# A change to a kernel

A Trainium2 kernel in raw Bass. Each change is traced through the code before it is run; then its result is given, and at the end why.

## The inputs

From the reference program:

~~~python
D_MODEL = 1024
BATCH = 1
SEQ = 1024
DEPTH = 1
DEC_BATCH = 8
DEC_SEQ = 8
PAST_LEN = 1024
PAGE_SIZE = 128
SB_HEADS = 8
SB_HEAD_DIM = 64
SB_WIDTH = SB_HEADS * SB_HEAD_DIM
Q_BLOCK = 128
SB_BIAS_INIT = -6.0
SSM_INNER = D_MODEL
SSM_HEAD_DIM = 64
SSM_HEADS = SSM_INNER // SSM_HEAD_DIM
SSM_GROUPS = 2
SSM_STATE = 128
CONV_WIDTH = 4
SSM_CHUNK = 128
CONV_DIM = SSM_INNER + 2 * SSM_GROUPS * SSM_STATE
PEER_HEADS = 8
PEER_KEYS = 128
PEER_EXPERTS = PEER_KEYS * PEER_KEYS
PEER_KEY_DIM = 256
PEER_TOPK = 16
PEER_TOKEN_BLOCK = 128
EPS = 1e-6
IN_SPLIT_SIZES = (SB_WIDTH, SB_WIDTH, SB_WIDTH, SSM_INNER, CONV_DIM, SSM_HEADS, D_MODEL, D_MODEL)
IN_PROJ_COLS = 3 * SB_WIDTH + SSM_INNER + CONV_DIM + SSM_HEADS + 2 * D_MODEL
kernel_name = 'hybrid_stickbreak_ssd_peer_decode_step'
~~~

The reference program's inputs, by name, type and shape:

~~~text
x_prompt: float32 [1, 1024, 1024]
x_sample: float32 [8, 8, 1024]
cache_k: float32 [1, 80, 128, 8, 64]
cache_v: float32 [1, 80, 128, 8, 64]
state_conv: float32 [1, 8, 3, 1536]
state_ssm: float32 [1, 8, 16, 64, 128]
page_table: int32 [8, 8]
c_prompt: float32 [1, 1024]
c_sample: float32 [8, 1024]
norm1_w: float32 [1, 1024]
norm2_w: float32 [1, 1024]
w_ada: float32 [1, 1024, 6144]
b_ada: float32 [1, 6144]
w_in: float32 [1, 1024, 6160]
sb_bias: float32 [1, 8]
conv_w: float32 [1, 4, 1536]
conv_b: float32 [1, 1536]
dt_bias: float32 [1, 16]
a_log: float32 [1, 16]
d_skip: float32 [1, 16]
ssm_norm_w: float32 [1, 1024]
w_br_attn: float32 [1, 512, 1024]
w_br_ssm: float32 [1, 1024, 1024]
w_out: float32 [1, 1024, 1024]
peer_w_query: float32 [1, 1024, 2048]
peer_keys1: float32 [1, 128, 128]
peer_keys2: float32 [1, 128, 128]
peer_u: float32 [1, 16384, 1024]
peer_v: float32 [1, 16384, 1024]
norm_f_w: float32 [1024]
~~~

## The kernel

This version passes the check below. Parts that the changes do not touch are left out, as marked.

~~~python
from contextlib import ExitStack, contextmanager
import numpy as np
import concourse.bass as bass
from concourse import mybir
ALU = mybir.AluOpType
ACT = mybir.ActivationFunctionType
AX = mybir.AxisListType
F32 = mybir.dt.float32
F16 = mybir.dt.float16
I32 = mybir.dt.int32
U32 = mybir.dt.uint32
P = 128
D = 1024
KC = D // P
# ... lines 15 to 34 left out
EH, TOPK, NK = 8, 16, 128
GRP = 4
NGRP = NK // GRP
# ... lines 38 to 42 left out
FULL = EH * TOPK
BLOCKS = 2
NROWS = BLOCKS * FULL
# ... lines 46 to 51 left out
LEAD, FIRST, TURN, TAIL = 8, 16, 32, 8
# ... lines 53 to 58 left out
NCH = 44
RING = 4
# ... lines 61 to 70 left out
    def __init__(self, eng, sem, passed=None):
        self.eng, self.sem, self.passed, self.base, self.n = eng, sem, passed, 0, 0
# ... lines 73 to 102 left out
    same = r // LS == q // LS
# ... lines 104 to 111 left out
def build(nc, a):
    with ExitStack() as top:
        taken = []
        def sem(name):
            taken.append(nc.alloc_semaphore(name=name))
            return taken[-1]
# ... lines 118 to 153 left out
        s["row_v"], s["row_u"] = keep("row_v", [P, NROWS], U32), keep("row_u", [P, NROWS], U32)
        s["row_gate"], s["row_coef"] = keep("row_gate", [P, NROWS]), keep("row_coef", [P, NROWS])
# ... lines 156 to 158 left out
                nc.sbuf_tensor("onehot_space", [P, 7 * SUB * NK], F16) as s["onehots"], \
# ... lines 160 to 180 left out
class Norm:
    def __init__(self, nc, sem, name, src, squares, s, psum, chunks=KC, rstd=None, splits=SPLITS):
# ... lines 183 to 197 left out
    def roots(self, act):
        for i, (t0, n) in enumerate(self.splits):
# ... lines 200 to 219 left out
    def vector(self, dve):
        for i, (t0, n) in enumerate(self.splits):
# ... lines 222 to 252 left out
class Sweep:
    def __init__(self, nc, ctx, sem, name, tops, ring, spare=()):
        self.tops, self.ring = tops, ring
# ... lines 256 to 264 left out
    def load_turn(self, eng, turn, per, k, src):
        if not isinstance(turn, int) or turn * per + k >= self.ring:
# ... lines 267 to 270 left out
    def vector(self, dve, turn, per, k, first=0):
# ... lines 272 to 274 left out
        out = self.tops[:, n:n + 1] if isinstance(n, int) else self.tops[:, bass.ds(n, 1)]
        dve.tensor_reduce(out, self.buf[k % self.ring], AX.X, ALU.max, apply_absolute_value=True).then_inc(self.swept, 1)
class Turned:
# ... lines 278 to 280 left out
        self.rows = ctx.enter_context(nc.sbuf_tensor(name + "_rows", [P, 2, D], F32))
# ... lines 282 to 288 left out
        at = k * self.FILLS + fill
# ... lines 290 to 298 left out
    def scalar(self, act, turn, per, k, fill, first=0):
        at, slot = k * self.FILLS + fill, k % 2
# ... lines 301 to 305 left out
        if fill == self.FILLS - 1:
            act.wait_ge(self.taken, turn * (per * self.FILLS) + at + 1 + len(self.banks))
            n = turn * per + (first + k)
            to = self.a["u_rows"][n] if isinstance(n, int) else self.a["u_rows"][bass.ds(n, 1)].rearrange(
# ... lines 310 to 358 left out
def product(pe, bank, left, right, first, last):
    for x, parts in ((0, (0, 1)), (1, (0,))):
        for q, (t0, n) in enumerate(SPLITS):
# ... lines 362 to 369 left out
def ada_phase(nc, a, s, sem):
# ... lines 371 to 373 left out
    with ExitStack() as ctx:
        ring = ctx.enter_context(nc.sbuf_tensor("ada_ring", [P, MOD_FIRST, KC, P], F32))
        cond = ctx.enter_context(nc.sbuf_tensor("cond", [P, KC, N], F32))
        rows = ctx.enter_context(nc.sbuf_tensor("mod_rows", [N, MOD_FIRST, P], F32))
# ... lines 378 to 382 left out
        x_in = [sem(f"x_in{k}") for k in range(2)]
# ... lines 384 to 389 left out
        with nc.Block() as block:
            @block.sync
            def _(sp):
# ... lines 393 to 400 left out
                for k in range(KC):
                    sp.dma_start(s["x"][:, k, :], a["x"][:, k, :]).then_inc(x_in[k * 2 // KC], 16)
# ... lines 403 to 406 left out
            def _(act):
                act.wait_ge(small_in, 48)
                act.activation(cond_act[:, :, :], cond[:, :, :], ACT.Silu).then_inc(cond_ready, 1)
                norm.scalar(act, x_in)
# ... lines 411 to 446 left out
def project_phase(nc, a, s, sem):
    TURNS = NCH // RING
    with ExitStack() as ctx:
        def sb(name, shape):
            return ctx.enter_context(nc.sbuf_tensor(name, shape, F32))
        ring, w_in = s["w_in"], s["w_in_loaded"]
# ... lines 453 to 491 left out
        with nc.Block() as block:
# ... lines 493 to 502 left out
            def _(sp):
# ... lines 504 to 506 left out
                with sp.Fori(1, TURNS) as i:
# ... lines 508 to 529 left out
            def _(pe):
                def turn(i, last, swept=None):
                    for u in range(RING):
# ... lines 533 to 535 left out
                        for k in range(KC):
                            if isinstance(i, int) and u == 0:
# ... lines 538 to 550 left out
                with pe.Fori(1, CH_X // RING) as i:
                    turn(i, False, i)
                with pe.Fori(CH_X // RING, CH_G // RING) as i:
                    turn(i, False)
                with pe.Fori(CH_G // RING, TURNS - 1) as i:
                    turn(i, False, i - LATE_SWEEP)
                turn(TURNS - 1, True, TURNS - 1 - LATE_SWEEP)
# ... lines 558 to 572 left out
            def _(act):
# ... lines 574 to 589 left out
                def take(i, func, row0, dest, swept, last=False):
                    for u in range(RING):
# ... lines 592 to 601 left out
                        for j, (t0, n) in enumerate(SPLITS):
# ... lines 603 to 617 left out
                with act.Fori(CH_Z // RING, CH_X // RING) as i:
# ... lines 619 to 621 left out
                with act.Fori(CH_X // RING, CH_G // RING) as i:
                    act.wait_ge(unit_ready, i + 1)
                    for u in range(RING):
                        b = u % 2
                        for j, (t0, n) in enumerate(SPLITS):
# ... lines 627 to 643 left out
                with act.Fori(CH_G // RING, TURNS - 1) as i:
                    take(i, ACT.Sigmoid, 0, a["proj"], i - LATE_SWEEP)
                take(TURNS - 1, ACT.Sigmoid, 0, a["proj"], TURNS - 1 - LATE_SWEEP, True)
# ... lines 647 to 652 left out
            def _(dve):
# ... lines 654 to 666 left out
                def take_scales(i):
                    scales.take(dve, link.link, i)
                    if isinstance(i, int) and i == 0:
# ... lines 670 to 729 left out
                def set_unit(i):
                    dve.wait_ge(banks_free, i * (RING * NS) + 2 * NS)
                    if isinstance(i, int) and i == 0:
# ... lines 733 to 749 left out
                with dve.Fori(0, n) as i, link.turns(i, n, PER):
                    turn(i + 1, swept=i + 1)
                n = (CH_G - CH_X) // RING
                with dve.Fori(0, n) as i, link.turns(i, n, PER + 6 * RING):
                    turn(i + CH_X // RING, lambda u: convolve(i * RING + u))
                n = TURNS - 1 - CH_G // RING
                with dve.Fori(0, n) as i, link.turns(i, n, PER):
                    turn(i + CH_G // RING, swept=i + CH_X // RING)
                set_unit(TURNS - 1)
# ... lines 759 to 771 left out
def attend_phase(nc, a, s, sem):
    with ExitStack() as ctx:
# ... lines 774 to 847 left out
        V_LOAD_AT = {step: k for k, step in enumerate((*range(1, 9), *range(13, 21)))}
        V_SWEEP_AT = {step: k for k, step in enumerate((*range(3, 11), *range(16, 24)))}
        assert len(V_LOAD_AT) == len(V_SWEEP_AT) == V_PASS and V_PASS % GRP == 0
        def rounds(eng, body):
            for u in range(2):
                body(0, u)
            with eng.Fori(1, HEADS // 2) as i:
                for u in range(2):
                    body(i, u)
        with nc.Block() as block:
            @block.sync
            def _(sp):
                def load_pages(c, part):
                    for q in range(part * NSEQ // 2, (part + 1) * NSEQ // 2):
                        for j in range(NPAGE):
                            at = q * NPAGE + j
                            page = sp.value_load(pages[0:1, at:at + 1], min_val=0, max_val=POOL - 1)
                            part_of = slice(c, c + 1) if isinstance(c, int) else bass.ds(c, 1)
                            src = a["cache_k"][bass.ds(page, 1), :, part_of, :].rearrange("o p c k -> (o p) (c k)")
                            sp.dma_start(kp[:, q, j, :], src).then_inc(k_in[part], 16)
                def load(h, u):
                    row = h * HD if isinstance(h, int) else bass.ds(h * HD, HD)
                    rows = slice(row, row + HD) if isinstance(h, int) else row
# ... lines 871 to 882 left out
                with sp.Fori(1, HEADS // 2) as i:
# ... lines 884 to 897 left out
            def _(pool):
                def fetch(h, u):
                    cols = bass.ds(h * HD, HD) if not isinstance(h, int) else slice(h * HD, h * HD + HD)
                    pool.tensor_copy(v[:, u, :, :], s["v_tok"][:, 0:TILES, cols]).then_inc(v_ready, 1)
                def fetch_pages(c, part):
                    cols = slice(c * P, (c + 1) * P) if isinstance(c, int) else bass.ds(c * P, P)
# ... lines 904 to 920 left out
                with pool.Fori(1, HEADS // 2) as i:
# ... lines 922 to 1065 left out
            def _(dve):
# ... lines 1067 to 1113 left out
                def sample(i, u, n):
                    if isinstance(i, int) and u == 0:
                        new_part(n)
                    z = zp[:, :].rearrange("p (j r) -> p j r", r=P)
                    at = SLOTS_OF_FIRST if isinstance(i, int) else SLOTS
# ... lines 1119 to 1122 left out
                    if step == at["soften"]:
                        dve.wait_ge(s_logged, i + 1)
                        if isinstance(i, int):
                            dve.wait_ge(new_ready, 2)
                        heads = slice(2 * i, 2 * i + 2) if isinstance(i, int) else bass.ds(i * 2, 2)
# ... lines 1128 to 1138 left out
                def head(i, u):
                    base = i * (2 * NSTEP) + u * NSTEP
                    bias = bias_v[:, u:u + 1]
                    dve.tensor_copy(bias, s["par"][:, bass.ds(i * 2 + (u + W_SB), 1)] if not isinstance(i, int) else
# ... lines 1143 to 1196 left out
                with dve.Fori(1, HEADS // 2) as i, link.turns(i - 1, HEADS // 2 - 1, per):
# ... lines 1198 to 1200 left out
            def _(act):
# ... lines 1202 to 1206 left out
                def keep_scores(i):
                    act.wait_ge(zp_done, i * 2 + 2)
                    at = slice(i, i + 1) if isinstance(i, int) else bass.ds(i, 1)
# ... lines 1210 to 1228 left out
                def take_past(i):
                    act.wait_ge(o_turned, i + 1)
                    at = slice(i, i + 1) if isinstance(i, int) else bass.ds(i, 1)
# ... lines 1232 to 1237 left out
                def sample(i, u, n):
                    first = isinstance(i, int) and u == 0
# ... lines 1240 to 1247 left out
                    at = SLOTS_OF_FIRST if isinstance(i, int) else SLOTS
# ... lines 1249 to 1257 left out
                def load_v(i, k):
                    g = i * (V_PASS // GRP) + k // GRP
                    src = a["v"][g, :, k % GRP, :] if isinstance(i, int) else a["v"][
                        bass.ds(g, 1), :, k % GRP, :].rearrange("o p d -> p (o d)")
                    v_sweep.load_turn(act, i, V_PASS, k, src)
                def head(i, u):
                    base = i * (2 * NSTEP) + u * NSTEP
                    bias = bias_a[:, u:u + 1]
                    act.copy(bias, s["par"][:, bass.ds(i * 2 + (u + W_SB), 1)] if not isinstance(i, int) else
# ... lines 1267 to 1300 left out
                    for half in range(2):
                        cols = slice(half * HALF, (half + 1) * HALF)
                        act.dma_start(a["o"][bass.ds(at, HD) if not isinstance(i, int) else slice(at, at + HD), cols],
# ... lines 1304 to 1306 left out
                rounds(act, head)
# ... lines 1308 to 1351 left out
        ring = sb("ada_rest", [P, RING, KC, P])
# ... lines 1353 to 1695 left out
def merge_phase(nc, a, s, sem):
    with ExitStack() as ctx:
# ... lines 1698 to 1727 left out
        with nc.Block() as block:
# ... lines 1729 to 1736 left out
            def _(sp):
# ... lines 1738 to 1746 left out
                with sp.Fori(1, KC // 2) as i:
# ... lines 1748 to 1753 left out
                with sp.Fori(1, KC // 2) as i:
# ... lines 1755 to 1758 left out
                sp.dma_start(a["x_mid"], x[:, :, :]).then_inc(x_out, 16)
                sp.wait_ge(x_out, 16)
            @block.tensor
            def _(pe):
# ... lines 1763 to 1767 left out
                with pe.Fori(0, KC // 2) as i:
                    for u in range(2):
                        pe.wait_ge(br_in[u], (i + 1) * 64)
                        for j, (t0, n) in enumerate(SPLITS):
# ... lines 1772 to 1778 left out
                        for j, (t0, n) in enumerate(SPLITS):
# ... lines 1780 to 1788 left out
                with pe.Fori(0, KC // 2) as i:
                    for u in range(2):
                        pe.wait_ge(out_in[u], (i + 1) * 16)
                        pe.wait_ge(mix_taken, i * 2 + u + 1)
                        for j, (t0, n) in enumerate(SPLITS):
# ... lines 1794 to 1801 left out
            def _(act):
# ... lines 1803 to 1807 left out
                with act.Fori(0, 2 * KC) as i:
# ... lines 1809 to 1815 left out
            def _(dve):
# ... lines 1817 to 1830 left out
                with dve.Fori(0, KC // 2) as i:
                    for u in range(2):
                        dve.wait_ge(br_in[u], (i + 1) * 64)
                        for j, (t0, n) in enumerate(SPLITS):
# ... lines 1835 to 1844 left out
                with dve.Fori(0, KC // 2) as i, link.turns(i, KC // 2, 2):
                    for u in range(2):
# ... lines 1847 to 1851 left out
                        src = [(t0, ps[:, u * NS + j, 0:min(n, SEQ - t0)]) for j, (t0, n) in enumerate(SPLITS)]
# ... lines 1853 to 1859 left out
def query_phase(nc, a, s, sem):
    with ExitStack() as ctx:
# ... lines 1862 to 1887 left out
        with nc.Block() as block:
# ... lines 1889 to 1913 left out
            def _(pe):
                def queries(c, beside=None):
# ... lines 1916 to 1920 left out
                    for q, (t0, n) in enumerate(SPLITS):
# ... lines 1922 to 1933 left out
                def scores(c):
                    pe.wait_ge(q_taken, 4 + (c + 1) * NS)
                    for b, (t0, t1) in enumerate(BANK):
# ... lines 1937 to 1951 left out
            def _(act):
                def take(c):
                    if c >= 2:
                        act.wait_ge(sc_done, (c - 1) * 3)
                    for q, (t0, n) in enumerate(SPLITS):
# ... lines 1957 to 1985 left out
            def _(dve):
                link = Chain(dve, chain)
                def take(c):
                    if c >= 2:
                        dve.wait_ge(sc_out[c % 2], 16 * (c // 2))
                    for b, (t0, t1) in enumerate(BANK):
# ... lines 1992 to 2072 left out
    def chunk(self, per=1, off=0, to=1):
        n = (self.n + off) // to * per
        return n if self.i is None else self.i * (TURN // to * per) + n
def dots_phase(nc, a, s, sem):
    with ExitStack() as ctx:
# ... lines 2078 to 2096 left out
        row_dot = sb("row_dot", [P, NROWS])
# ... lines 2098 to 2133 left out
        w_in, g_in = sem("first_w_in"), sem("first_g_in")
        v_hi, v_split, weighed, a_hi, a_split = (
# ... lines 2136 to 2140 left out
        TURNS = (NK - LEAD - FIRST - TAIL) // TURN
# ... lines 2142 to 2165 left out
        assert sum(ROWS_FIRST) + (DENSE - 1) * sum(ROWS_TURN) + sum(ROWS_TAIL) == NROWS, (
            sum(ROWS_FIRST), sum(ROWS_TURN), sum(ROWS_TAIL))
        with nc.Block() as block:
            @block.sync
            def _(sp):
# ... lines 2171 to 2183 left out
                with sp.Fori(0, TURNS) as i:
# ... lines 2185 to 2206 left out
                    sp.wait_ge(w_out[r], 16 * (NTB // 2 + 1))
                load_w(EARLY, NTB)
            @block.gpsimd
            def _(pool):
                for n in range(NROWS):
                    if n % FULL == 0:
                        pool.wait_ge(rows_kept, n // FULL + 1)
                    if n >= RR:
                        pool.wait_ge(row_dotted, n - RR + 1)
                    pool.indirect_dma_start(
                        row[n % RR], None, a["u_rows"].rearrange("n p d -> (n p) d"),
                        bass.IndirectOffsetOnAxis(s["row_u"][:, n:n + 1], axis=0)).then_inc(row_in[n % RR], 16)
            @block.tensor
            def _(pe):
                def turn_tokens():
                    for f in range(TOK_FILLS):
                        if f >= 2:
                            pe.wait_ge(tok_taken, f - 1)
                        t0 = TILE_AT[f // 2]
                        for j in range(4):
                            mm = pe.transpose(tok_ps(f)[:, j * P:(j + 1) * P], s["h"][:, f % 2 * 4 + j, t0:t0 + P],
                                              const[:, C_ID:C_ID + P])
                        mm.then_inc(tok_turned, 1)
                def weights(t, n):
                    b = n // 4
                    pe.wait_ge(left_ready, t * NSUB + b + 1)
                    pe.wait_ge(right_ready, t * NSUB + b + 2)
                    pe.wait_ge(w_taken, t * WG + n + 1)
                    for m in range(4):
                        k = (n % 4) * 4 + m
                        for x in range(2):
                            mm = pe.matmul(w_ps[:, n % 4, m * NK:(m + 1) * NK], left[:, b % 2, k // 2, :, k % 2],
                                           right[:, b % 2, x, k // 2, :, k % 2], start=(x == 0), stop=(x == 1))
                    mm.then_inc(w_done, 1)
                def turn(t):
                    pe.wait_ge(picked, BLOCKS + t + 1)
                    pe.wait_ge(kept, t + 1)
                    for e in range(3):
                        mm = pe.transpose(pick_ps[:, e * P:(e + 1) * P], pick[:, e, :],
                                          const[:, C_ID:C_ID + P])
                    mm.then_inc(turned, 1)
                def dots(at, beside=None):
                    pe.wait_ge(u_split, at.chunk(off=1))
                    for q, (t0, n) in enumerate(DSPLITS):
                        if at.i is not None or at.n > 0:
                            pe.wait_ge(gelu_done, at.chunk(ND, -1) + (q + 1))
                        for k in range(KC):
                            mm = triple(pe, ps[:, q, 0:n], lambda x: u16[:, x, at.n % 4, k, :],
                                        lambda y: h16[:, y, k, t0:t0 + n], k == 0, k == KC - 1)
                        mm.then_inc(dot_done, 1)
                        if beside:
                            beside(q)
                pe.sem_inc(w_done, 2 * 4)
                turn_tokens()
                for x in range(LEAD):
                    dots(lead(x))
                pe.wait_ge(tok_taken, TOK_FILLS)
                for x in range(FIRST):
                    if x == 4:
                        scales.turn(pe, 0)
# ... lines 2267 to 2273 stand in the diff
                            def beside(q):
                                if x == 0 and q == 0:
                                    turn(t)
                                for n in due(x, q):
                                    weights(t, n)
                            dots(body(i, y, x), beside)
                for x in range(TAIL):
                    def beside(q):
                        if x == 0 and q == 0:
                            turn(DENSE - 1)
                        for n in due_last(x, q):
                            weights(DENSE - 1, n)
                    dots(tail(x), beside)
            @block.scalar
            def _(act):
                def lead_part(at):
                    r = (at.n + 2) % 4
                    act.wait_ge(u_in[r], at.chunk(16, 2, 4) + 16)
                    if at.i is not None or at.n >= 2:
                        act.wait_ge(dot_done, at.chunk(ND, -1))
                    act.activation(u16[:, 0, r, :, :], u[:, r, :, :], ACT.Copy,
                                   scale=units[:, U_SCALE:U_SCALE + 1]).then_inc(u_hi, 1)
                def gelu(at, beside=None):
                    r = at.n % 2
                    if at.i is not None or at.n >= 2:
                        act.wait_ge(g_out[r], at.chunk(16, 0, 2))
                    for q, (t0, n) in enumerate(DSPLITS):
                        act.wait_ge(dot_done, at.chunk(ND) + (q + 1))
                        act.activation(gl[:, r, t0:t0 + n], ps[:, q, 0:n], ACT.Gelu_apprx_tanh,
                                       scale=units[:, DOT_UNIT:DOT_UNIT + 1]).then_inc(gelu_done, 1)
                        if beside:
                            beside(q)
                    act.wait_ge(gelu_done, at.chunk(ND) + ND)
                    act.dma_start(a["g"][at.chunk()], gl[:, r, :]).then_inc(g_out[r], 16)
                def exps(t):
                    act.wait_ge(val_ready, t + 1)
                    act.activation(pick[:, 2, :], pick[:, 2, :], ACT.Exp).then_inc(val_exp, 1)
                def places(t):
                    act.wait_ge(turned, t + 1)
                    act.wait_ge(right_ready, t * NSUB + 1)
                    act.copy(place[:, :, :], pick_ps[:, 0:2 * P].rearrange("p (e c) -> p e c", c=P)).then_inc(placed, 1)
                    act.activation(gate[:, 0, :], pick_ps[:, 2 * P:3 * P], ACT.Copy, scale=GATE_UP).then_inc(placed, 1)
                def weights(t, n):
                    r = (n // 8) % 2
                    if n % 8 == 0:
                        act.wait_ge(w_out[r], t * 32 + 16 * (n // 16 + 1))
                    act.wait_ge(w_done, t * WG + (n + 1 + 2 * 4))
                    k = (n % 8) * 4
                    act.activation(w_stage[:, r, :, k:k + 4].rearrange("p e t -> p t e"),
                                   w_ps[:, n % 4, :].rearrange("p (t e) -> p t e", e=NK), ACT.Copy,
                                   scale=1.0 / GATE_UP).then_inc(w_taken, 1)
                    if n % 8 == 7:
                        act.wait_ge(w_taken, t * WG + (n + 1 + 4))
                        act.dma_start(a["w"][t * 4 + n // 8], w_stage[:, r, :, :]).then_inc(w_out[r], 16)
                def lead_v(j):
                    act.wait_ge(v_in[j], 16)
                    if j < GRP - 1:
                        act.wait_ge(dot_done, (GROUP_AT + j + 1) * ND)
                    else:
# ... lines 2333 to 2335 left out
                def lead_a(j):
                    act.wait_ge(weighed, j + 1)
# ... lines 2338 to 2358 left out
                with act.Fori(0, TURNS) as i:
# ... lines 2360 to 2372 left out
                for x in range(TAIL):
# ... lines 2374 to 2389 left out
                    if x == TAIL - 2:
                        lead_v(1)
                        lead_v(GRP - 1)
                        act.wait_ge(row_dotted, NROWS)
                        act.activation(row_dot[:, :], row_dot[:, :], ACT.Gelu_apprx_tanh).then_inc(row_acted, 1)
            @block.vector
            def _(dve):
# ... lines 2397 to 2423 left out
                def select(t, piece):
# ... lines 2425 to 2461 left out
                    if piece == 10:
# ... lines 2463 to 2466 left out
                        for n, (by, op) in enumerate(((4, ALU.logical_shift_right), (15, ALU.bitwise_and),
# ... lines 2468 to 2552 left out
                rows = iter(range(NROWS))
# ... lines 2554 to 2604 left out
                def rest_v(at, j):
                    dve.wait_ge(v_hi, at + 1)
                    dve.scalar_tensor_tensor(group["v_part"](1, j), group["v"][:, j, :],
                                             units[:, V_SCALE:V_SCALE + 1], group["v_part"](0, j), ALU.mult,
                                             ALU.subtract).then_inc(v_split, 1)
                def weigh(j):
                    if j == 0:
                        dve.wait_ge(g_in, 16)
                        dve.wait_ge(w_in, 32)
                    x = group["w"][:, :, j, :]
                    dve.tensor_tensor(x, x, by_block(group["g"][:, j, :]), ALU.mult).then_inc(weighed, 1)
                def rest_a(j):
                    dve.wait_ge(a_hi, j + 1)
                    dve.scalar_tensor_tensor(by_block(group["a"][:, 1, j, :]), group["w"][:, :, j, :],
                                             units[:, A_SCALE:A_SCALE + 1], by_block(group["a"][:, 0, j, :]), ALU.mult,
                                             ALU.subtract).then_inc(a_split, 1)
                rest_v(0, 0)
                for j in range(GRP):
                    weigh(j)
                rest_v(1, 1)
                rest_v(2, GRP - 1)
                rest_v(3, 2)
                for j in range(GRP):
                    rest_a(j)
                dve.wait_ge(row_acted, 1)
                dve.tensor_tensor(s["row_coef"][:, :], row_dot[:, :], s["row_gate"][:, :], ALU.mult)
def sums_phase(nc, a, s, sem):
    with ExitStack() as ctx:
        def sb(name, shape, dt=F32):
            return ctx.enter_context(nc.sbuf_tensor(name, shape, dt))
        group = s["first"]
        w = [group["w"], sb("w_groups", [P, NTB, GRP, TB])]
        gl = group["g"]
        v = [group["v"], sb("v_group", [P, GRP, D])]
        v16_odd = sb("v_parts", [P, 2, GRP, D], F16)
        a16 = [group["a"], sb("act_parts", [P, 2, GRP, TD], F16)]
        def v_part(r, x, j):
            return v16_odd[:, x, j, :] if r else group["v_part"](x, j)
        RR = 5
        spare = sb("rows_in", [P, RR - 1, D])
        row = [s["rstd"][:, 0:D]] + [spare[:, r, :] for r in range(RR - 1)]
        sum_unit = sb("sum_unit", [P, 1])
        BANKS, HELD = 4, 4
        ps = ctx.enter_context(nc.psum_tensor("totals_ps", [P, BANKS + HELD, 512], F32))
        back_ps = ps[:, BANKS, :]
        row_in = [sem(f"row_in{r}") for r in range(RR)]
        row_added = sem("row_added")
        back_done, back_taken, held_taken = sem("back_done"), sem("back_taken"), sem("held_taken")
        w_in = [sem(f"wt_in{r}") for r in range(2)]
        v_in = [sem(f"v_in{r}") for r in range(2)]
        g_in = sem("g_in")
        weighed, a_hi, a_split, v_hi, v_split = (
            sem("weighed"), sem("a_hi"), sem("a_split"), sem("v_hi"), sem("v_split"))
        sum_done, sum_taken, chain = sem("sum_done"), sem("sum_taken"), sem("sums_chain")
        acc, units = s["acc"], s["units"]
        PER = KC * ND
        EVERY = PER // HELD
        MOVED = PER - HELD
        WORKED = NGRP - 2
        big = [s["h"][:, :, TD + x * P:TD + (x + 1) * P] for x in range(BLOCKS)]
# ... lines 2665 to 2671 stand in the diff
            sem("y_final"), sem("y_out"), sem("dense_gated"), sem("rows_gated"))
        squares_added, rows_squared, rows_folded = sem("squares_added"), sem("rows_squared"), sem("rows_folded")
        squares = s["onehots"][:, 0:6 * TD].bitcast(F32).rearrange("p (r t) -> p r t", t=TD)
        row_squares = s["onehots"][:, 2 * GRP * TD:4 * GRP * TD].bitcast(F32)[:, 0:KC * (SEQ - TD + TS)]
        row_squares = row_squares.rearrange("p (k t) -> p k t", k=KC)
        norm = Norm(nc, sem, "norm_f", acc, squares, s, ps[:, BANKS:BANKS + NS, :],
                    splits=((TD, T - TD), *DSPLITS))
        def square_of(k):
            return squares[:, 1 + (k + 1) % 2 if k else 0, :]
        x_slots = [s["u"][:, :, :, :].rearrange("p j k e -> p (j k e)"), s["scores"],
                   spare[:, :, :].rearrange("p r d -> p (r d)")]
        def x_of(k):
            return x_slots[k // 3][:, k % 3 * T:(k % 3 + 1) * T]
        def flat(x):
            return x.rearrange("p (b t) -> p b t", t=TB)
        def held(at):
            return at % EVERY == EVERY - 1
        def bank(at):
            return BANKS + at // EVERY if held(at) else (at - at // EVERY) % BANKS
        def rounds(eng, turn, first=0):
            for r in range(2 * first):
                turn(r, r % 2, r // 2)
            with eng.Fori(first, LOOPS) as i:
                for r in range(2):
                    turn(i * 2 + r, r, i)
            turn(LAST - 1, 0, LOOPS)
            turn(LAST, 1, LOOPS)
        with nc.Block() as block:
            @block.sync
            def _(sp):
                def load_v(g, r):
                    sp.dma_start(v[r][:, :, :], a["v"][g]).then_inc(v_in[r], 16)
                def load_w(g, r):
                    cols = slice(g * GRP, (g + 1) * GRP) if isinstance(g, int) else bass.ds(g * GRP, GRP)
                    sp.dma_start(w[r].rearrange("p b e t -> p b (e t)"),
                                 a["w"][:, :, cols, :].rearrange("b p e t -> p b (e t)")).then_inc(w_in[r], 16)
                def load_g(g):
                    cols = slice(g * GRP, (g + 1) * GRP) if isinstance(g, int) else bass.ds(g * GRP, GRP)
                    sp.dma_start(gl[:, :, :], a["g"][cols, :, :].rearrange("e p t -> p e t")).then_inc(g_in, 16)
# ... lines 2711 to 2716 stand in the diff
                    for k in range(KC):
                        if k == 0:
# ... lines 2719 to 2732 stand in the diff
                        return
                    sp.wait_ge(v_split, g * GRP + GRP)
                    load_v(g + 2, r)
                    sp.wait_ge(a_split, g * GRP + GRP)
                    load_w(g + 2, r)
                rounds(sp, turn)
                for k in range(KC):
                    sp.wait_ge(y_ready, k + 1)
                    sp.dma_start(a["y_out"][:, k, :], acc[:, k, :]).then_inc(y_out, 16)
                sp.wait_ge(y_out, 16 * KC)
            @block.tensor
            def _(pe):
                def back(b):
                    pe.wait_ge(row_added, 1 + FULL * (b // 2 + 1))
                    if b > 0:
                        pe.wait_ge(back_taken, b)
                    else:
                        pe.wait_ge(held_taken, 1)
                    const = s["const"]
                    for n in range(4):
                        k = b % 2 * 4 + n
                        mm = pe.transpose(back_ps[:, n * P:(n + 1) * P], big[b // 2][:, k, :], const[:, C_ID:C_ID + P])
                    mm.then_inc(back_done, 1)
                def total(g, r, i):
                    pe.wait_ge(v_split, g * GRP + GRP)
                    pe.wait_ge(a_split, g * GRP + GRP)
                    for m in range(KC):
                        for q, (t0, n) in enumerate(DSPLITS):
                            at = m * ND + q
                            if not held(at):
                                pe.wait_ge(sum_taken, g * MOVED + at - at // EVERY + 1)
                            begins = not held(at) or isinstance(g, int) and g == 0
                            ends = not held(at) or isinstance(g, int) and g == LAST
                            for j in range(GRP):
                                mm = triple(pe, ps[:, bank(at), 0:n],
                                            lambda x: v_part(r, x, j)[:, m * P:(m + 1) * P],
                                            lambda y: a16[r][:, y, j, t0:t0 + n], begins and j == 0,
                                            ends and j == GRP - 1)
                            mm.then_inc(sum_done, 1)
                            if isinstance(g, int) and g == LAST and m in (2, 3):
                                back(m * ND - 4 + q)
                pe.sem_inc(sum_done, PER)
                rounds(pe, total, 1)
                pe.wait_ge(back_taken, BACKS)
                pe.wait_ge(held_taken, NS)
                ones = s["const"][:, C_ONE:C_ONE + P]
                pe.wait_ge(rows_folded, 2)
                for k in range(2):
                    mm = pe.matmul(norm.psum[:, 0, 0:T - TD], ones, row_squares[:, k, :], start=(k == 0),
                                   stop=(k == 1))
                mm.then_inc(norm.summed, 1)
                for k in (0, *range(DVE_ADDS + 1, KC)):
                    if k == 0:
                        pe.wait_ge(squares_added, DVE_ADDS)
                    else:
                        pe.wait_ge(norm.squared, k + 1)
                    for q, (t0, n) in enumerate(DSPLITS):
                        mm = pe.matmul(norm.psum[:, 1 + q, 0:n], ones, square_of(k)[:, t0:t0 + n], start=(k == 0),
                                       stop=(k == KC - 1))
                        if k == KC - 1:
                            mm.then_inc(norm.summed, 1)
            @block.scalar
            def _(act):
                def lead_v(r, j):
                    act.activation(v_part(r, 0, j), v[r][:, j, :], ACT.Copy,
                                   scale=units[:, V_SCALE:V_SCALE + 1]).then_inc(v_hi, 1)
                def lead_a(g, r, j):
                    act.wait_ge(weighed, g * GRP + j + 1)
                    act.activation(flat(a16[r][:, 0, j, :]), w[r][:, :, j, :], ACT.Copy,
# ... lines 2802 to 2809 left out
                def turn(g, r, i):
                    if not isinstance(g, int) or g < LAST:
# ... lines 2812 to 2816 left out
                rounds(act, turn)
                def take_back(b):
                    act.wait_ge(back_done, b + 1)
                    x = back_ps.rearrange("p (k t) -> p k t", t=P)
                    k = slice(b % 2 * 4, (b % 2 + 1) * 4)
                    act.copy(big[b // 2][:, k, :], x).then_inc(back_taken, 1)
                def square(k):
                    act.wait_ge(dense_gated, k + 1)
                    if k > 2:
                        act.wait_ge(squares_added, k - 2)
                    act.activation(square_of(k), acc[:, k, 0:TD], ACT.Square).then_inc(norm.squared, 1)
                act.wait_ge(weighed, NGRP * GRP)
                square(0)
                square(1)
                take_back(0)
                take_back(1)
                square(2)
                take_back(2)
                take_back(3)
                square(3)
                act.wait_ge(rows_gated, 1)
                act.wait_ge(sum_done, NGRP * PER)
                act.activation(row_squares, acc[:, :, TD:T], ACT.Square).then_inc(rows_squared, 1)
                for k in range(4, KC):
                    square(k)
                norm.roots(act)
            @block.vector
            def _(dve):
                link = Chain(dve, chain)
                def weigh(g, r, i, js):
                    for j in js:
                        if j == 0:
                            dve.wait_ge(w_in[r], i * 16 + 16)
                            dve.wait_ge(g_in, g * 16)
                        x = w[r][:, :, j, :]
                        dve.tensor_tensor(x, x, flat(gl[:, j, :]), ALU.mult).then_inc(weighed, 1)
                def rest_v(g, r, js):
                    for j in js:
                        dve.wait_ge(v_hi, g * GRP + j + 1)
                        dve.scalar_tensor_tensor(v_part(r, 1, j), v[r][:, j, :], units[:, V_SCALE:V_SCALE + 1],
                                                 v_part(r, 0, j), ALU.mult, ALU.subtract).then_inc(v_split, 1)
                def rest_a(g, r, js):
                    for j in js:
                        dve.wait_ge(a_hi, g * GRP + j + 1)
                        dve.scalar_tensor_tensor(flat(a16[r][:, 1, j, :]), w[r][:, :, j, :],
                                                 units[:, A_SCALE:A_SCALE + 1], flat(a16[r][:, 0, j, :]),
                                                 ALU.mult, ALU.subtract).then_inc(a_split, 1)
                def add(g, m):
                    for q, (t0, n) in enumerate(DSPLITS):
                        at = m * ND + q
                        if held(at) and g < LAST:
                            continue
                        dve.wait_ge(sum_done, (g + 1) * PER + at + 1)
                        x = acc[:, m, t0:t0 + n]
                        if g == 0 or held(at):
                            ins = dve.tensor_scalar(x, ps[:, bank(at), 0:n], sum_unit[:, :], None, ALU.mult)
                        else:
                            ins = dve.scalar_tensor_tensor(x, ps[:, bank(at), 0:n], sum_unit[:, :], x, ALU.mult,
                                                           ALU.add)
                        ins.then_inc(held_taken if held(at) else sum_taken, 1)
                def add_row(n):
                    dve.wait_ge(row_in[n % RR], 16 * (n // RR + 1))
                    dve.wait_ge(row_added, n + 1)
# ... lines 2880 to 2889 stand in the diff
                        rest_v(n, o, range(GRP))
                    if m == KC // 2 + 2:
                        rest_a(n, o, range(GRP))
# ... lines 2893 to 2903 stand in the diff
                                add_row(x)
                        if more:
                            if m < 2:
                                weigh(n, o, k, (2 * m, 2 * m + 1))
                            elif m < 4:
                                rest_v(n, o, (2 * m - 4, 2 * m - 3))
                            elif m < 6:
                                rest_a(n, o, (2 * m - 8, 2 * m - 7))
                        add(g, m)
                        if g == LAST:
                            gated(m)
                            if m == ROWS_GATED:
                                gated_rows()
                            if 1 < m < 2 + DVE_ADDS:
# ... lines 2918 to 2924 stand in the diff
                    dve.scalar_tensor_tensor(to, to, s["mod"][:, 5 * KC + k, 0:1], x_of(k)[:, 0:TD], ALU.mult,
# ... lines 2926 to 2931 stand in the diff
                    for k in range(KC):
                        to = acc[:, k, TD:SEQ]
                        dve.scalar_tensor_tensor(to, to, s["mod"][:, 5 * KC + k, 0:1], x_of(k)[:, TD:SEQ],
                                                 ALU.mult, ALU.add)
                    link.wait(link.base + link.n)
                    for k in range(KC):
                        to = acc[:, k, SEQ:T]
                        ins = dve.tensor_tensor(to, to, x_of(k)[:, SEQ:T], ALU.add)
                    ins.then_inc(rows_gated, 1)
                def add_squares(k):
                    dve.wait_ge(norm.squared, k + 1)
                    if k > 1:
                        dve.wait_ge(squares_added, k - 1)
                    total = square_of(0)
                    dve.tensor_tensor(total, total, square_of(k), ALU.add).then_inc(squares_added, 1)
                for done in (weighed, v_split, a_split):
                    dve.sem_inc(done, GRP)
                dve.sem_inc(sum_taken, BANKS)
                link.mark(dve.tensor_tensor(sum_unit[:, :], units[:, A_UNIT:A_UNIT + 1],
                                            units[:, V_UNIT:V_UNIT + 1], ALU.mult))
                link.link(dve.memset(acc[:, :, TD:T], 0.0))
                dve.sem_inc(row_added, 1)
                for g in range(NGRP):
                    turn(g, g % 2, g // 2)
                norm.vector(dve)
                for k in range(KC):
                    x = acc[:, k, :]
                    dve.scalar_tensor_tensor(x, x, s["par"][:, W_NF + k:W_NF + k + 1], s["rstd"][:, :], ALU.mult,
                                             ALU.mult).then_inc(y_ready, 1)
            @block.gpsimd
# ... lines 2962 to 2967 stand in the diff
                    pool.indirect_dma_start(
                        row[n % RR], None, a["v"].rearrange("g p j d -> (g p j) d"),
                        bass.IndirectOffsetOnAxis(s["row_v"][:, n:n + 1], axis=0)).then_inc(row_in[n % RR], 16)
                for n in range(NROWS):
                    fetch_row(n)
                pool.wait_ge(rows_squared, 1)
                for i, n in enumerate((4, 2)):
                    if i > 0:
                        pool.wait_ge(rows_folded, i)
                    to = row_squares[:, 0:n, :]
                    pool.tensor_tensor(to, to, row_squares[:, n:2 * n, :], ALU.add).then_inc(rows_folded, 1)
OUTS = {
    "y_out": (P, KC, T), "k_out": (4, P, T), "v_out": (T, AW), "conv_out": (P, 12, 1 + NSEQ, CW - 1),
    "ssm_out": (1 + NSEQ, NST, D),
}
def chunked(w):
    k, m = w.shape
    return w.reshape(k // P, P, m // P, P).transpose(2, 1, 0, 3)
def channels(v):
    return v.reshape(-1, P).T
def wide(v):
    return np.broadcast_to(v[None, :], (P, v.size))
def laid_out(i):
    x = np.concatenate([i["x_prompt"][0], i["x_sample"].reshape(TS, D)])
    c = np.concatenate([i["c_prompt"], i["c_sample"]])
    w = i["w_in"][0]
    ends = np.cumsum([0, AW, AW, AW, D, CONV, SH, D, D])
    q, k, v, z, xbc, dt, ga, gs = (w[:, ends[n]:ends[n + 1]] for n in range(8))
    par = np.concatenate([
        channels(i["norm1_w"][0]), channels(i["norm2_w"][0]), channels(i["norm_f_w"]),
        channels(i["ssm_norm_w"][0]), channels(np.repeat(i["d_skip"][0], SP_)), channels(i["b_ada"][0]),
        wide(i["sb_bias"][0]), channels(i["conv_b"][0]),
        i["conv_w"][0].reshape(CW, 12, P).transpose(2, 1, 0).reshape(P, 12 * CW),
        wide(i["dt_bias"][0]), wide(i["a_log"][0]),
    ], axis=1)
    return {
        "const": constants(),
        "par": par,
        "x": x.T.reshape(KC, P, T).transpose(1, 0, 2),
        "cond": c.T.reshape(KC, P, 1 + NSEQ).transpose(1, 0, 2),
        "w_ada": chunked(i["w_ada"][0]),
        "w_in": chunked(np.concatenate([q, k, z, xbc, ga, gs], axis=1)),
        "w_v": v.reshape(KC, P, AW).transpose(1, 0, 2),
        "w_dt": dt.reshape(KC, P, SH).transpose(1, 0, 2),
        "state_conv": i["state_conv"][0].reshape(NSEQ, CW - 1, 12, P).transpose(3, 2, 0, 1),
        "state_ssm": i["state_ssm"][0].reshape(NSEQ, D, NST).transpose(0, 2, 1),
        "pages": i["page_table"].reshape(1, NSEQ * NPAGE),
        "cache_k": i["cache_k"][0].reshape(POOL, PAGE, 4, P).transpose(0, 3, 2, 1),
        "cache_v": i["cache_v"][0].reshape(POOL, PAGE, AW),
        "w_attn": chunked(i["w_br_attn"][0]),
        "w_ssm": chunked(i["w_br_ssm"][0]),
        "w_out": chunked(i["w_out"][0]),
        "w_query": chunked(i["peer_w_query"][0]),
        "keys": np.stack([i["peer_keys1"][0].T, i["peer_keys2"][0].T], axis=1),
        "u": i["peer_u"][0].reshape(NK, NK, KC, P).transpose(1, 3, 2, 0),
        "v": i["peer_v"][0].reshape(NK, NGRP, GRP, D).transpose(1, 0, 2, 3),
    }
SCRATCH = {"proj": (NCH, P, T), "o": (AW, T), "x_mid": (P, KC, T), "w": (NTB, P, NK, TB)}
def kernel(**inputs):
    import concourse.bacc as bacc
# ... lines 3028 to 3051 left out
~~~

## The check

Each version is built for the chip and then run in the instruction-level simulator with its race detector on. The run must end, and the outputs must be finite and agree with the reference within bounds. A version can fail by a data race, a semaphore race, a deadlock, NaN or inf, wrong values, a read of memory that it has not written, or a refusal by the build. The simulator fills memory that was never written with NaN and refuses most reads of bytes that still belong to an earlier tile.

## Change 1, to the kernel above

~~~diff
--- before.py
+++ after.py
@@ -2267,7 +2267,7 @@
                     if x == 6:
                         scales.spread_out(pe, 0)
                     dots(first(x))
-                with pe.Fori(0, TURNS) as i:
+                for i in range(TURNS):
                     for y in range(2):
                         for x in range(HALF_TURN):
                             t = i * 2 + y
@@ -2665,7 +2665,8 @@
         BACKS = BLOCKS * 2
         LAST = NGRP - 1
         LOOPS = (NGRP - 2) // 2
-        x_in = sem("x_in2")
+        x_in, x_late_in = sem("x_in2"), sem("x_late_in")
+        X_LATE = 6
         ROWS_GATED = 3
         DVE_ADDS = 5
         y_ready, y_out, dense_gated, rows_gated = (
@@ -2711,6 +2712,8 @@
                 sp.sem_inc(w_in[0], 16)
                 for r in range(2):
                     sp.wait_ge(s["g_out"][r], 16 * NK // 2)
+                sp.wait_ge(weighed, GRP)
+                load_g(1)
                 load_w(1, 1)
                 load_v(1, 1)
                 def load_x():
@@ -2719,14 +2722,17 @@
                             sp.wait_ge(v_split, LAST * GRP)
                         if k == 3:
                             sp.wait_ge(a_split, LAST * GRP)
-                        if k == 6:
+                        if k == X_LATE:
                             sp.wait_ge(row_added, 1 + NROWS)
-                        sp.dma_start(x_of(k), a["x_mid"][:, k, :]).then_inc(x_in, 16)
+                        sp.dma_start(x_of(k), a["x_mid"][:, k, :]).then_inc(x_in if k < X_LATE else x_late_in, 16)
                 def turn(g, r, i):
                     if isinstance(g, int) and g == LAST:
                         return
-                    sp.wait_ge(weighed, g * GRP + GRP)
-                    load_g(g + 1)
+                    if isinstance(g, int) and g == 0:
+                        sp.wait_ge(weighed, 2 * GRP)
+                    else:
+                        sp.wait_ge(weighed, g * GRP + GRP)
+                        load_g(g + 1)
                     if isinstance(g, int) and g == LAST - 1:
                         load_x()
                     if isinstance(g, int):
@@ -2880,10 +2886,7 @@
                     to, x = big[n // FULL], row[n % RR].rearrange("p (k d) -> p k d", d=P)
                     dve.scalar_tensor_tensor(to, x, s["row_coef"][:, n:n + 1], to, ALU.mult,
                                              ALU.add).then_inc(row_added, 1)
-                def first_turn(m, rows, n, o, k):
-                    for at, x in enumerate(rows):
-                        if 2 + at * (KC - 2) // len(rows) == m:
-                            add_row(x)
+                def first_turn(m, n, o, k):
                     if m == KC // 2:
                         weigh(n, o, k, range(GRP))
                     if m == KC // 2 + 1:
@@ -2893,11 +2896,11 @@
                 def turn(g, r, i):
                     more = g < LAST
                     n, o, k = g + 1, 1 - r, i + r
-                    rows = range(NROWS * g // WORKED, NROWS * (g + 1) // WORKED) if g < WORKED else ()
+                    rows = range(NROWS * (g - 1) // WORKED, NROWS * g // WORKED) if 0 < g <= WORKED else ()
                     for m in range(KC):
                         if g == 0:
                             add(g, m)
-                            first_turn(m, rows, n, o, k)
+                            first_turn(m, n, o, k)
                             continue
                         for at, x in enumerate(rows):
                             if at * KC // len(rows) == m:
@@ -2918,7 +2921,9 @@
                                 add_squares(m - 1)
                 def gated(k):
                     if k == 0:
-                        dve.wait_ge(x_in, 16 * KC)
+                        dve.wait_ge(x_in, 16 * X_LATE)
+                    if k == X_LATE:
+                        dve.wait_ge(x_late_in, 16 * (KC - X_LATE))
                     dve.wait_ge(held_taken, (k + 1) // 2)
                     dve.wait_ge(sum_taken, BANKS + LAST * MOVED + (k + 1) * ND - (k + 1) // 2)
                     to = acc[:, k, 0:TD]
@@ -2926,6 +2931,7 @@
                                              ALU.add).then_inc(dense_gated, 1)
                 def gated_rows():
                     dve.wait_ge(back_taken, BACKS)
+                    dve.wait_ge(x_late_in, 16 * (KC - X_LATE))
                     own = acc[:, :, SEQ:T].rearrange("p k (q l) -> p k q l", l=LS)
                     gate = s["mod"][:, 5 * KC:6 * KC, 1:].unsqueeze(3).to_broadcast([P, KC, NSEQ, LS])
                     link.mark(dve.tensor_tensor(own, own, gate, ALU.mult))
@@ -2962,6 +2968,7 @@
             def _(pool):
                 for r in range(2):
                     pool.wait_ge(s["g_out"][r], 16 * NK // 2)
+                pool.wait_ge(weighed, 2 * GRP)
                 def fetch_row(n):
                     if n >= RR:
                         pool.wait_ge(row_added, n - RR + 1 + 1)
~~~

### Trace

1. Hunks in order.
- PE in `dots_phase`: `pe.Fori(0, TURNS)` becomes `for i in range(TURNS)`. Touches `t`, `body(i, y, x)` and the wait values.
- New semaphore `x_late_in` and constant `X_LATE = 6`.
- SP prologue of `sums_phase`: adds `sp.wait_ge(weighed, GRP)` and `load_g(1)`. Touches `gl`, `g_in`, `weighed`.
- `load_x`: chunks 6 and 7 now increment `x_late_in` instead of `x_in`.
- SP `turn`: an int `g == 0` only waits `weighed >= 8`; every other turn waits and calls `load_g(g + 1)`.
- DVE `first_turn`: no rows in turn 0. The row schedule is shifted to `0 < g <= WORKED`.
- DVE `gated` and `gated_rows`: split waits on `x_in` and `x_late_in`.
- Pool: adds `pool.wait_ge(weighed, 2 * GRP)` before the row fetches.

2. Unrolled PE loop. TURNS = (128-8-16-8)/32 = 3, so i is 0, 1, 2 as plain ints. Does any helper treat an int differently? `chunk` tests `self.i is None`, and `i * (TURN // to * per) + n` takes ints: i = 1 adds 32 chunks, i = 2 adds 64. `dots` tests `at.i is not None or at.n > 0`, which still holds for i = 0. `weights(t, n)` forms `t * WG + n + 1` and `turn(t)` forms `BLOCKS + t + 1`, with t from 0 to 5. `beside` is called inside the same iteration, so its closure sees the current x and t. `body` and `due` are left out, but the printed uses of i are plain arithmetic. The semaphore values match those of the loop with registers. Closed on the printed lines.

3. Shifted rows on DVE. NGRP = 128/4 = 32, LAST = 31, WORKED = 30, NROWS = 256. g = 1 gives range(0, 8); g = 15 gives range(119, 128); g = 30 gives range(247, 256). All 256 rows are covered, in order. `back` needs `row_added` 129 and 257; it runs in PE's group 31, and the last DVE row is in turn 30. For g = 30 `more` is still true, so the weighing of group 31 proceeds. No row is lost.

4. Pool wait. `weighed` gets 4 from `dve.sem_inc(done, GRP)`, then 4 more when DVE weighs group 1 in turn 0 at m = 4. Could Pool and DVE wait on each other? Turn 0 no longer calls `add_row`, so it does not need Pool. DVE's first row wait is in turn 1, after `weighed` has reached 8. No cycle here.

5. X loads. x_in gets 6 x 16 = 96, and `gated(0)` waits for 96. `x_late_in` gets 2 x 16 = 32, and `gated_rows` at m = 3 waits for 32. Chunks 6 and 7 sit in `x_slots[2]`, which is `spare`. Their loads wait for `row_added >= 257`, so the last row has been read. Both semaphores are waited only at the whole count. `gated_rows` reads all x_of(k) after `gated(3)` and after its own wait, therefore after both waits. SP reaches `load_x` in turn LAST-1 = 30 and blocks there at k = 6 until DVE's turn 30 ends; the `load_g(31)` that DVE needs for that turn is issued before `load_x`. Closed.

6. G loads, first trip. After the prologue's `sp.wait_ge(weighed, GRP)`, met by the initial 4, `load_g(1)` issues `sp.dma_start(gl[:, :, :], ...).then_inc(g_in, 16)`. `load_w(1, 1)` and `load_v(1, 1)` follow. Then `rounds(sp, turn)` runs. Which g does turn 0 receive? The call passes no `first`, so it is 0: `for r in range(2 * first)` is empty, and trip 0 is inside `with eng.Fori(first, LOOPS) as i`, as `turn(i * 2 + r, r, i)`. There i is a loop register value, not an int. The file itself separates the cases with `isinstance(g, int)`, for instance `bass.ds(g * GRP, GRP)` in `load_g`. Also `if isinstance(g, int): return` comes before the `load_v(g + 2, r)` calls, which only works if the loop's g is not an int.

7. So is the new branch `if isinstance(g, int) and g == 0` ever taken by SP? The only int values reaching SP's `turn` are LAST - 1 = 30 and LAST = 31. The branch is dead. Trip i = 0, r = 0 takes the else arm: `sp.wait_ge(weighed, g * GRP + GRP)` is 4, already met, and `load_g(g + 1)` is `load_g(1)` a second time.

8. What orders the two `load_g(1)` DMAs? Both write all of `gl` and increment `g_in`. SP has no wait on `g_in`, and the `weighed >= 4` test adds nothing between them. The Trainium skill, on DMA, says that two DMAs through one engine or queue are not ordered in their writes and that only the completion semaphore orders them. That is a write against a write on the same bytes of `gl`, with nothing between, on every schedule.

9. Consequences for DVE. `weigh(1, ...)` waits `dve.wait_ge(g_in, g * 16)`, i.e. 16. Two DMAs in flight now add 32 to that semaphore, so 16 may be made from parts of both, and the second load may write `gl` while `tensor_tensor(x, x, flat(gl[:, j, :]), ...)` reads it. The bytes are the same for group 1. For group 2 the wait is 32, which the duplicate already supplies: DVE may multiply group 2's weights by group 1's `gl` while SP's `load_g(2)`, issued at `weighed >= 8`, writes it. A middle trip, g = 15, waits 240 while 16 loads can already have been issued, so the count remains one load ahead until the end.

10. Order of the faults. DVE gets to `weigh(1)` only at m = 4 of turn 0, after five `add` calls that wait on PE's sums. SP issues the second `load_g(1)` right after two other DMA issues. The overlapping writes to `gl` are therefore met before the wait on `g_in` that different increments can meet; wrong values would come later still. The duplicated load needs no special timing.

11. Forecast: the version should fail. The first fault is a data race on `gl` between the prologue's `load_g(1)` and the loop's `load_g(g + 1)` at g = 0, from a guard that tests for an int where the loop gives a register. The semaphore race on `g_in` is the near second; stale `gl` values for group 2 onward are third. The other hunks close.

Verdict before the run: it fails with a data race (chance of passing: 4 in 100).

### Result

The version failed with a data race.

~~~text
RaceCondition: Single-core race (core 0)
WRITE(onehot_space) without proper synchronization with prior op WRITE(onehot_space) that updates g_in to 16, but this WRITE only waited on g_in >= 0 since its last clear or decrement (1 increments before that are not counted). Both are SDMA packets (numbered per (queue, engine) ring, over the whole run, in the order their producers registered them): prior is packets on HWDGE queue of SP (qSPDynamicHW) engines 0,1,2,3,4,5,6,7,8,9,10,11,12,13,14,15 (#589 on engine 0); current is packets on HWDGE queue of SP (qSPDynamicHW) engines 0,1,2,3,4,5,6,7,8,9,10,11,12,13,14,15 (#592 on engine 0): same ri [cut]
Prior Instruction I-31660 :  SP DMACopy wait:S[weighed]>=4 out=[dt.float32@onehot_space_set:[[7168, 128], [832, 4], [1, 832]]] in=[dt.float32@tmp_g_set+425984:[[832, 128], [106496, 4], [1, 832]]] queue=qSPDynamicHW mode=Copy oob_is_err=True cce_op=AluOpType.bypass single_packet=False ant_dge_precooked=True  update:S[g_in]+=16
Current Instruction I-31683 :  SP DMACopy out=[dt.float32@onehot_space_set:[[7168, 128], [832, 4], [1, 832]], R64[SP_bcreg0_lo:SP_bcreg0_hi]] in=[dt.float32@tmp_g_set:R[SP_tmp_31681][[832, 128], [106496, 4], [1, 832]], R64[SP_bcreg0_lo:SP_bcreg0_hi]] queue=qSPDynamicHW mode=Copy oob_is_err=True cce_op=AluOpType.bypass single_packet=False ant_dge_precooked=True  update:S[g_in]+=16
~~~

## Trying a fix

Steps 6 to 8 found this: I-31660, waiting for weighed at 4, is the prologue's load_g(1); I-31683, with a register source, is the loop's repeat. SP must receive g = 0 as an int, and the int turns 0 and 1 must still load v and w.

~~~diff
--- before.py
+++ after.py
@@ -2736,5 +2736,4 @@
                     if isinstance(g, int) and g == LAST - 1:
                         load_x()
-                    if isinstance(g, int):
                         return
                     sp.wait_ge(v_split, g * GRP + GRP)
@@ -2742,5 +2741,5 @@
                     sp.wait_ge(a_split, g * GRP + GRP)
                     load_w(g + 2, r)
-                rounds(sp, turn)
+                rounds(sp, turn, 1)
                 for k in range(KC):
                     sp.wait_ge(y_ready, k + 1)
~~~

With first = 1, turn 0 takes the guarded arm and turn 1 issues load_g(2) after weighed reaches 8; each later load likewise follows the weighing of the group before, so g_in holds one load per group. Turns 0 and 1 still fetch v and w for groups 2 and 3, and turn 30 alone returns early. The wait for 8 in turn 0 needs only loads already issued. The residual risk is a fault in the shifted rows or late X loads that the first race hid. Chance of passing: 88 in 100.

The patched version passed the check.

The run confirms the cause and the patch together: the race between the two loads is gone and no second fault showed. The patch cures it and keeps the change; it was not run on a chip. "turn 30 alone returns early" is false: turn 31 returns at its first guard. The wait for 8 also needs PE's sums for `add(0, 0)` to `add(0, 4)`. It holds `load_v(2, 0)` and `load_w(2, 0)` back, an overlap given up, although turn 1's own wait already guards `load_g(2)`.

## Why change 1 failed

The Trainium skill, on DMA, gives the rule: writes of two DMAs on one queue are not ordered, and only the first one's completion semaphore orders them. Before the change, the loop's trip for g = 0 issued the single load of group 1, and each later load waited for the weighing of the group before, which had itself waited for that group's load.

On a chip, both writes carry the same bytes, but the extra 16 on `g_in` lets `weigh` of group 2 pass its wait for 32 before `load_g(2)` lands. A chip could therefore multiply by old or half-written values of `gl`; not run.

The trace in hindsight. Steps 6 to 8 decided it: the register g, the dead branch, and two unordered loads into `gl`. The result settles that pair.

Step 1 says "every other turn waits and calls `load_g(g + 1)`"; turn 31 returns first at `g == LAST`. Step 5 has SP blocked "until DVE's turn 30 ends"; the last of that turn's 9 rows is added at m = 7, before `add(30, 7)`, so SP is released slightly earlier, which changes nothing in the argument.

Recounted and sound: TURNS = 96/32 = 3; `range(0, 8)`, `range(119, 128)` and `range(247, 256)` for g = 1, 15 and 30; `x_in` 96, `x_late_in` 32; `g_in` 240 at g = 15 against 16 issued loads.

The second fault, `g_in` one load ahead, is absent from the patched version, where each of groups 1 to 31 is loaded once. Step 2 leaned partly on the left-out `body` and `due`. The pass supports steps 2 to 5 in the simulator, though no run tested those hunks alone.

To carry over. When a load is peeled out of a loop and its old copy is guarded by `isinstance(g, int) and g == 0`, check that the first trip really receives a Python int; in this kernel's `Fori` trip it is a register, and the load is issued twice.
